# A change to a kernel

A Trainium2 kernel in Tile. Each change is traced through the code before it is run; then its result is given, and at the end why.

## The inputs

From the reference program:

~~~python
D_MODEL = 1024
BATCH = 1
SEQ = 512
DEPTH = 2
GRID_W = 64
CTX_LEN = 256
N_MOD = 6
NORM_EPS = 1e-6
MLA_HEADS = 8
MLA_Q_RANK = 384
MLA_KV_RANK = 256
MLA_NOPE = 64
MLA_ROPE = 32
MLA_V = 64
ROPE_THETA = 10000.0
Q_BLOCK = 128
GDN_HEADS = 4
GDN_DK = 64
GDN_DV = 64
GDN_CONV = 3
GDN_CHUNK = 64
GLA_HEADS = 4
GLA_DK = 32
GLA_DV = 64
GLA_GATE_RANK = 16
GLA_NORMALIZER = 16.0
GLA_CHUNK = 16
FFN_HIDDEN = 2560
FFN_CONV = 3
D_MIX = MLA_HEADS * MLA_V + GDN_HEADS * GDN_DV + GLA_HEADS * GLA_DV
GDN_QKV = GDN_HEADS * (2 * GDN_DK + GDN_DV)
IN_SIZES = (MLA_Q_RANK, MLA_KV_RANK, MLA_ROPE,
            GDN_QKV, GDN_HEADS * GDN_DV, 2 * GDN_HEADS, 2 * GDN_HEADS,
            GLA_HEADS * GLA_DK, GLA_HEADS * GLA_DK, GLA_HEADS * GLA_DV, GLA_HEADS * GLA_DV,
            2 * GLA_GATE_RANK)
IN_SPLITS = tuple(int(s) for s in np.cumsum(IN_SIZES)[:-1])
D_IN_PROJ = sum(IN_SIZES)
kernel_name = 'hybrid_mla_gdn_gla_dit_block'
F32 = jnp.float32
~~~

The reference program's inputs, by name, type and shape:

~~~text
x: float32 [1, 512, 1024]
c: float32 [1, 1024]
ctx: float32 [1, 256, 1024]
c_ctx: float32 [1024]
w_ada: float32 [2, 1024, 6144]
b_ada: float32 [2, 6144]
norm_mix_pre: float32 [2, 1024]
norm_mix_post: float32 [2, 1024]
norm_ffn_pre: float32 [2, 1024]
norm_ffn_post: float32 [2, 1024]
w_in: float32 [2, 1024, 2512]
mla_q_norm: float32 [2, 384]
mla_w_uq: float32 [2, 384, 768]
mla_kv_norm: float32 [2, 256]
mla_w_ukv: float32 [2, 256, 1024]
gdn_conv_w: float32 [2, 3, 768]
gdn_a_log: float32 [2, 2, 4]
gdn_dt_bias: float32 [2, 2, 4]
gdn_norm: float32 [2, 64]
gla_w_gk: float32 [2, 2, 16, 128]
gla_b_gk: float32 [2, 2, 128]
gla_norm: float32 [2, 64]
w_out: float32 [2, 1024, 1024]
ffn_w_in: float32 [2, 1024, 5120]
ffn_b_in: float32 [2, 5120]
ffn_conv_w: float32 [2, 3, 5120]
ffn_conv_b: float32 [2, 5120]
ffn_w_out: float32 [2, 2560, 1024]
~~~

## The kernel

This version passes the check below. Parts that the changes do not touch are left out, as marked.

~~~python
import math
from contextlib import ExitStack, nullcontext
import numpy as np
import concourse.bacc as bacc
import concourse.bass as bass
import concourse.tile as tile
from concourse import mybir
from concourse.bass_utils import run_bass_kernel_spmd
F32 = mybir.dt.float32
F32R = mybir.dt.float32r
U32 = mybir.dt.uint32
AF = mybir.ActivationFunctionType
ALU = mybir.AluOpType
AX = mybir.AxisListType.X
PSUM = bass.MemoryType.PSUM
D = 1024
KT = 8
T = 768
TC = 256
DEPTH = 2
EPS = 1e-6
TCK = dict(schedule_with_timeline_sim=True)
QR, KVR = 384, 256
FH = 2560
NJ = FH // 128
KW = 772
XS, CS = (256, 768), (0, 256)
P_BA, P_G1, P_G2, P_QN, P_KVN, P_CW, P_BGK, P_FBI, P_FCW, P_FCB, P_HN, P_N = \
    0, 48, 56, 64, 67, 69, 87, 89, 129, 249, 289, 291
P_PO, P_N = P_N, P_N + 16
PA = (0, 2, 4, 6)
WP = ()
SQB = 3
PD = 3
PN = 4
SN = (8, 8)
NE = 2
VO = ((0, 2), (0,))
HS, HG, HA, HM, HP = 0, 0, 0, 0, 0
EP = (1, 1)
WO = ((4, 5, 6, 7, 0, 1, 2, 3), (4, 5, 6, 7, 0, 1, 2, 3))
SPF = 0
XT = (2, 0, 1, 0, 1, 0, 1, 0)
LM = 2
MOB = 1
HB = 14
NS = 2
NL = 2
SQ0, MG, PR = 0, 0, 0
ACB, RBB = 4, 2
WB, RB = 3, 2
R3, B3 = 0, 0
NF = 3
_C = {}
# ... lines 55 to 60 left out
C_N = _cn
def constants():
    c = np.zeros((128, C_N), np.float32)
    def put(n, a):
        c[:, _C[n][0]:_C[n][1]] = np.asarray(a, np.float32).reshape(128, -1)
# ... lines 66 to 68 left out
    same = (p[:, None] // 64) == (p[None, :] // 64)
# ... lines 70 to 103 left out
    cs = np.ones((128, T), np.float32)
# ... lines 105 to 111 left out
def drain(g):
    try:
        while True:
            next(g)
    except StopIteration as e:
        return e.value
class Net:
    def __init__(self, nc, tc, a, out, dbg=None, layers=DEPTH):
        self.nc, self.tc, self.a, self.out, self.dbg = nc, tc, a, out, dbg or {}
        self.uid, self.turn, self.ph = 0, {}, 0
        self.tags = "abcd"
        self.layers = layers
        with ExitStack() as es:
            self.es = es
            self.main()
    def nm(self, s):
        self.uid += 1
        return f"{s}_{self.uid}"
    def dump(self, name, ap):
        if name in self.dbg:
            self.nc.sync.dma_start(self.dbg[name], ap)
    def c(self, n):
        lo, hi = _C[n]
        return self.cst[:, lo:hi]
    def fm(self, col, n=1):
        return self.fmt[:, col:col + n]
    def dram(self, shape, tag, bufs=2):
        return self.dr.tile(shape, F32, name=self.nm(tag), tag=tag, bufs=bufs)
    def kt(self, dt=F32, name="k"):
        return self.F1.tile([128, KW], dt, name=self.nm(name), tag="k", bufs=4)
    def keep(self, tag):
        return self.F.tile([128, 512], F32, name=self.nm(tag), tag=tag, bufs=6)
    def ws(self, tag, n=512):
        return self.G.tile([128, n], F32, name=self.nm(tag), tag=tag, bufs=NF)
    def h2(self):
        return self.B.tile([128, 512], F32, name=self.nm("h"), tag="h", bufs=HB)
    def s1(self, pool=None):
        return (pool or self.B).tile([128, 256], F32, name=self.nm("s"), tag="s", bufs=4 if pool is None else 6)
    def bb(self):
        return self.ps.tile([128, 1024], F32, name=self.nm("bb"), tag="bb", bufs=2)
    def ab(self, tags=None):
        tags = tags or self.tags
        self.turn[tags] = n = self.turn.get(tags, -1) + 1
        t = tags[n % len(tags)]
        return self.ps.tile([128, 512], F32, name=self.nm(t), tag=t, bufs=1)
    def split(self, src, hi, lo, eng=None):
        self.nc.scalar.copy(hi, src)
        (eng or self.nc.vector).tensor_tensor(lo, src, hi.bitcast(F32), op=ALU.subtract)
    def raw(self):
        return self.W.tile([128, 1024], F32, name=self.nm("wr"), tag="wr", bufs=3)
    def wsplit(self, src, n=1024):
        raw = self.raw()
        self.nc.sync.dma_start(raw[:, :n], src)
        his, los = [], []
        for o in range(0, n, 512):
            w = min(512, n - o)
            hi = self.W.tile([128, 512], F32R, name=self.nm("wh"), tag="wh", bufs=WB)
            lo = self.W.tile([128, 512], F32R, name=self.nm("wl"), tag="wl", bufs=WB)
            self.split(raw[:, o:o + w], hi[:, :w], lo[:, :w], self.nc.gpsimd if (o // 512, self.ph) in WP else None)
            his.append(hi)
            los.append(lo)
        return his, los
    def mm(self, out, l, r, start, stop):
        self.nc.tensor.matmul(out, l, r, start=start, stop=stop)
    def transpose(self, out, src):
        self.nc.tensor.transpose(out, src, self.c("ident"))
    def fprod(self, ps, wh, wl, xh, xl, segs, nk, order=None, off=256):
        drain(self.fsteps(ps, wh, wl, xh, xl, segs, nk, order, off))
    def fsteps(self, ps, wh, wl, xh, xl, segs, nk, order=None, off=256):
        for a, b in segs:
            o = ps[:, off + a:off + b]
            for n, k in enumerate(order or range(nk)):
                sl = slice((k % 4) * 128, (k % 4 + 1) * 128)
                w1, w0 = wh[k // 4][:, sl], wl[k // 4][:, sl]
                self.mm(o, w0, xh[k][:, a:b], n == 0, False)
                self.mm(o, w1, xl[k][:, a:b], False, False)
                self.mm(o, w1, xh[k][:, a:b], False, n == nk - 1)
                yield
    def pace(self, n):
        while n and self.fill:
            try:
                next(self.fill[0])
                n -= 1
            except StopIteration:
                self.fill.pop(0)
    def rsqrt(self, out, ss, scale, bias):
        self.nc.scalar.activation(out, ss, AF.Sqrt, bias=bias, scale=scale)
        self.nc.vector.reciprocal(out, out)
    def ahead(self, n):
        return self.tc.high_priority(offset=n) if n else nullcontext()
    def small(self, n, tag, bufs=1, dt=F32):
        return self.S.tile([128, n], dt, name=self.nm(tag), tag=tag, bufs=bufs)
    def pool(self, name, side="left"):
        p = self.tc.tile_pool(name=name, bufs=1, side=side)
        return p, p.__enter__()
    @staticmethod
    def close(p):
        p.__exit__(None, None, None)
    def main(self):
        nc, tc, a = self.nc, self.tc, self.a
        ent = self.es.enter_context
        self.S = ent(tc.tile_pool(name="S", bufs=1))
        self.W = ent(tc.tile_pool(name="W", bufs=1))
        self.ps = ent(tc.tile_pool(name="ps", bufs=1, space=PSUM))
        self.dr = ent(tc.tile_pool(name="dr", bufs=1, space=bass.MemoryType.DRAM))
        S = self.S
        self.cT = S.tile([128, 256], F32, name="cTs")
        nc.sync.dma_start(self.cT, a["cT"])
        nc.scalar.activation(self.cT, self.cT, AF.Silu)
        self.cst = S.tile([128, C_N], F32, name="cst")
        self.ones = S.tile([128, 128], F32, name="ones")
        nc.vector.memset(self.ones, 1.0)
        self.eps = S.tile([128, 2], F32, name="eps")
# ... lines 225 to 233 left out
        self.bg = [self.ada(0, (0, 1), lambda: N.tile([128, 1024], F32, name=self.nm("aw"), tag="aw", bufs=8))]
        self.xt = []
        for k in range(KT):
            self.tick(XT[k])
            x = X.tile([128, T], F32, name=self.nm("x"), tag=f"x{k}")
# ... lines 239 to 251 left out
    def open_H(self):
        self.Hp, H = self.pool("H")
        self.hh = [H.tile([128, T], F32R, name=self.nm("hh"), tag=f"hh{k}") for k in range(KT)]
        self.hl = [H.tile([128, T], F32R, name=self.nm("hl"), tag=f"hl{k}") for k in range(KT)]
    def layer(self, l, later):
# ... lines 257 to 278 left out
        Bp, self.B = self.pool("B", "right")
# ... lines 280 to 293 left out
        mh, ml = ([M.tile([128, T], F32R, name=self.nm(z), tag=f"{z}{i}") for i in range(KT)] for z in ("mh", "ml"))
        def mixed(i):
            f = ml[i][:, o:].bitcast(F32)
            nc.sync.dma_start(f, self.mix[i][:, o:])
            self.split(f, mh[i][:, o:], ml[i][:, o:])
# ... lines 299 to 303 left out
        for k in range(KT):
            x = X.tile([128, T], F32, name=self.nm("x"), tag=f"x{k}")
# ... lines 306 to 316 left out
        y = [yl.tile([128, T], F32, name=self.nm("y"), tag=f"y{m}") for m in range(KT)]
# ... lines 318 to 359 left out
    def load_params(self, l):
        nc, a = self.nc, self.a
        self.fmt = self.S.tile([128, P_N], F32, name=self.nm("fmt"), tag="fmt", bufs=2)
        nc.sync.dma_start(self.fmt, a["fm"][l])
        self.row = self.S.tile([128, 16], F32, name=self.nm("row"), tag="row", bufs=2)
        nc.sync.dma_start(self.row, a["rowp"][l].partition_broadcast(128))
        self.wgk = self.S.tile([32, 256], F32, name=self.nm("wgk"), tag="wgk", bufs=1)
        nc.sync.dma_start(self.wgk, a["wgk"][l])
    def coefs(self, s, r):
        nc, m = self.nc, self.modTs[self.l]
        sc, sh = self.small(8, f"msc{r}", 2), self.small(8, f"msh{r}", 2)
        b = self.fm(P_BA + 24 * s, 16)
        nc.vector.tensor_tensor(sh, m[:, 3 * s, :, r], b[:, 0:8], op=ALU.add)
        nc.vector.tensor_tensor(sc, m[:, 3 * s + 1, :, r], b[:, 8:16], op=ALU.add)
        nc.vector.scalar_tensor_tensor(sc, sc, 1.0, self.fm(P_G2 if s else P_G1, 8), op0=ALU.add, op1=ALU.mult)
        return sc, sh
    def gate(self, s):
        nc, m = self.nc, self.modTs[self.l]
        out = []
        for r in range(2):
            g = self.small(8, f"mg{r}", 2)
            nc.vector.tensor_tensor(g, m[:, 3 * s + 2, :, r], self.fm(P_BA + 24 * s + 16, 8), op=ALU.add)
            nc.vector.tensor_tensor(g, g, self.fm(P_PO + 8 * s, 8), op=ALU.mult)
            out.append(g)
        return out
    def tick(self, n):
        for _ in range(n):
            if self.bg:
                try:
                    next(self.bg[0])
                except StopIteration:
                    self.bg.pop(0)
    def ada(self, l, mods, raw=None):
        nc = self.nc
        if l not in self.modTs:
            self.modTs[l] = self.S.tile([128, 6, 8, 2], F32, name=self.nm("modT"), tag="modT", bufs=2)
        for m in mods:
            for h in range(4):
# ... lines 398 to 408 left out
                part = self.W.tile([128, 256], F32, name=self.nm("part"), tag="part", bufs=1)
                nc.scalar.copy(part, pss[:, :256])
                for k in range(2):
                    self.mm(pss[:, 256 + 2 * k:258 + 2 * k], part[:, k * 128:(k + 1) * 128], self.c("sel2"), True, True)
                nc.vector.tensor_copy(self.modTs[l][:, m, 2 * h:2 * h + 2], pss[:, 256:260].rearrange("p (k r) -> p k r", r=2))
                yield
    def rms(self, N, src, a, b, copy=False):
        nc, n = self.nc, b - a
        nt = n // 128
        def tile(tag, bufs):
            return N.tile([128, 512], F32, name=self.nm(tag), tag=tag, bufs=bufs)[:, :n]
# ... lines 420 to 430 left out
        ps = self.ab()
        for t in range(nt):
            for i, z in enumerate(acc):
                self.mm(ps[:, t:t + 1], z[:, t * 128:(t + 1) * 128], self.ones[:, 0:1], i == 0, i == len(acc) - 1)
        r = self.small(4, "rms", 4)[:, :nt]
        self.rsqrt(r, ps[:, :nt], 1.0 / D, self.eps[:, 0:1])
        ps = self.ab()
        for t in range(nt):
            self.mm(ps[:, t * 128:(t + 1) * 128], r[:, t:t + 1].to_broadcast([128, 128]), self.c("ident"), True, True)
        if PR and not copy:
            return ps[:, :n]
# ... lines 442 to 444 left out
    def post(self, N, s, seg, y, g=None):
        nc, (a, b) = self.nc, seg
        g = (g or self.gate(s))[1 if a < 256 else 0]
        rb = self.rms(N, y, a, b)
        for k in range(KT):
            yk, xk = y[k][:, a:b], self.xt[k][:, a:b]
            nc.vector.scalar_tensor_tensor(yk, yk, g[:, k:k + 1], rb, op0=ALU.mult, op1=ALU.mult)
            (nc.vector, nc.gpsimd)[k % 2].tensor_tensor(xk, xk, yk, op=ALU.add)
    def prenorm(self, N, s, seg, rb=None):
# ... lines 454 to 456 left out
        for k in range(KT):
            v = N.tile([128, 512], F32, name=self.nm("v"), tag="sq", bufs=SQB)[:, :b - a]
# ... lines 459 to 468 left out
    def project_in(self, later):
        nc, l, last = self.nc, self.l, self.last
        w = self.a["w_in"][l]
        XC = [XS, CS]
        o = 256 if last else 0
        def fmt(i, segs=XC):
            wh, wl = self.wsplit(w[i])
            ps = self.bb()
            yield from self.fsteps(ps, wh, wl, self.hh, self.hl, segs, KT)
            self.tick(1)
            return ps
        def gate(x):
            for i in range(2):
                ps = yield from fmt(14 + 2 * x + i, self.osegs)
                m = self.kt(name="zg")
                nc.scalar.activation(m[:, o:T], ps[:, 256 + o:], AF.Silu)
                nc.gpsimd.tensor_scalar(m[:, o:T], m[:, o:T], self.fm(P_HN + x), 1.0, op0=ALU.mult, op1=ALU.mult)
                nc.sync.dma_start(self.zd[x][:, i, o:], m[:, o:T])
        def tok(pool, tag):
            return pool.tile([128, 6, 256], F32, name=self.nm(tag), tag=tag)
        def misc():
# ... lines 490 to 495 left out
            for a, b in XC:
                self.mm(ps[:, 256 + a:256 + b], self.c("selkr"), self.misc[:, a:b], True, True)
            nc.scalar.copy(cse[:, :T], ps[:, 256:])
            nc.sync.dma_start(self.krope, cse[:, :T])
# ... lines 500 to 502 left out
            for d in range(2):
                ps = self.bb()
                for a, b in XC:
                    self.mm(ps[:, 256 + a:256 + b], self.wgk[:, d * 128:(d + 1) * 128], self.misc[0:32, a:b], True, True)
                e, m = self.kt(name="e")[:, :T], self.kt(name="m")[:, :T]
                bias = self.fm(P_BGK + d)
# ... lines 509 to 512 left out
                nc.gpsimd.tensor_tensor(e, e, m, op=ALU.subtract)
                self.spd.append(self.dram([128, T], f"sp{d}"))
                nc.sync.dma_start(self.spd[d], e)
            if not SPF:
# ... lines 517 to 522 left out
        def gdn(m):
            dst = dsts[m]
            for i in range(2):
# ... lines 526 to 528 left out
                for a, b in segs:
                    nt, t0 = (b - a) // 128, a // 128
                    pt = self.ab()
                    for t in range(nt):
                        c = a + t * 128 + (2 if a else 0)
                        self.transpose(pt[:, t * 128:(t + 1) * 128], y[:, c:c + 128])
                    pv = pt[:, :nt * 128].rearrange("p (t c) -> p t c", c=128)
                    nc.scalar.copy(dst[:, t0:t0 + nt, i * 128:(i + 1) * 128], pv)
                    if m != 1:
                        sq = self.F2.tile([128, 512], F32, name=self.nm("sq"), tag="sq", bufs=2)
# ... lines 539 to 542 left out
        def projections():
# ... lines 544 to 566 left out
            for lst, n, base, pcol, segs, oo in ((self.ckv, 2, 9, P_KVN, XC, 0), (self.cq, 3, 11, P_QN, self.osegs, o)):
                s0 = None
                for i in range(n):
# ... lines 570 to 574 left out
                    nc.sync.dma_start(d[:, oo:], g[:, oo:T])
                    lst.append(d)
                    if s0 is not None:
                        nc.gpsimd.tensor_tensor(sq[:, oo:T], s0[:, oo:T], sq[:, oo:T], op=ALU.add)
# ... lines 579 to 581 left out
                for t in tl:
                    self.mm(ps[:, t:t + 1], s0[:, t * 128:(t + 1) * 128], self.ones[:, 0:1], True, True)
                ro = 0 if n == 2 else 6
                self.rsqrt(self.rr[:, ro + tl[0]:ro + 6], ps[:, tl[0]:6], 1.0 / (128 * n), self.eps[:, 0:1])
# ... lines 586 to 598 left out
        before = [gdn(1)] if last else [gdn(1), gate(0)]
# ... lines 600 to 610 left out
    def gdn_gates(self):
        nc, l = self.nc, self.l
        ab = self.small(96, "abt")
# ... lines 614 to 620 left out
        ab = ab.rearrange("p (t e) -> p t e", e=16)
        av, bv = ab[:, :, 0:8], ab[:, :, 8:16]
        sh = [128, 6, 8]
        def sm(tag):
            return self.small(48, tag).rearrange("p (t e) -> p t e", e=8)
        z, e, g = sm("gz"), sm("ge"), sm("gg")
        nc.vector.tensor_tensor(z, av, self.row[:, 8:16].unsqueeze(1).to_broadcast(sh), op=ALU.add)
        nc.scalar.activation(e, z, AF.Abs)
        nc.scalar.activation(e, e, AF.Exp, scale=-1.0)
# ... lines 630 to 632 left out
        nc.scalar.activation(na, self.row[:, 0:8], AF.Exp)
        nc.vector.scalar_tensor_tensor(g, g, -1.0, na.unsqueeze(1).to_broadcast(sh), op0=ALU.mult, op1=ALU.mult)
        self.beta = be = sm("gb")
        nc.scalar.activation(be, bv, AF.Exp, scale=-1.0)
        nc.vector.tensor_scalar(be, be, 1.0, None, op0=ALU.add)
        nc.vector.reciprocal(be, be)
        ps = self.ab()
        cc = ps[:, 0:48].rearrange("p (t e) -> p t e", e=8)
        self.mm(cc[:, :, 0:4], self.c("triF"), g[:, :, 0:4], True, True)
        self.mm(cc[:, :, 4:8], self.c("triR"), g[:, :, 4:8], True, True)
        self.mm(ps[:, 48:96], self.c("bd64"), g.rearrange("p t e -> p (t e)"), True, True)
        self.gc = gc = sm("gc")
        nc.vector.tensor_copy(gc, cc)
# ... lines 646 to 652 left out
        for src, dst in ((eg, self.egs), (ek, self.eks)):
            for c in range(2):
                hs = slice(64 * c, 64 * c + 64)
                nc.gpsimd.tensor_copy(dst[hs].rearrange("p (t c) h -> p t c h", c=2)[:, :, c], src[hs, :, 0:4])
                for t in range(6):
                    n = self.rstep(2 * t + c)
                    nc.gpsimd.tensor_copy(dst[hs, n], src[hs, t, 4:8])
        gm = self.small(96, "gm").rearrange("p (c t e) -> p c t e", c=2, e=8)
        for c in range(2):
            nc.gpsimd.tensor_scalar(gm[:, c], g, self.c("pc")[:, c:c + 1], 1.0, op0=ALU.mult, op1=ALU.mult)
        ps = self.ab()
        gmv = gm.rearrange("p c t (x h) -> p (c t x) h", h=2)
        for h2 in range(2):
            self.mm(ps[64 * h2:64 * h2 + 64, 0:48], self.ones[:, 0:64], gmv[:, :, h2], True, True)
        self.gl = self.small(48, "gl", 2)
        nc.scalar.activation(self.gl, ps[:, :48], AF.Exp)
        self.gl = self.gl.rearrange("p (c t d x) -> p c t d x", c=2, t=6, d=2)
    @staticmethod
    def rstep(c):
        return 3 - c if c < 4 else 15 - c
# ... lines 673 to 685 left out
    def padded(self, u, ps, segs, bias=None, off=256):
# ... lines 687 to 698 left out
    def gdn_prep(self, qtok, ssv):
# ... lines 700 to 705 left out
        self.KQ, self.AT, self.TT = [None] * 6, [None] * 6, [None] * 6
        for n, t in enumerate((0, 1, 2, 5, 3, 4)):
            nx = 1 if (last and t < 2) else 2
            self.gt = "bcd"[n % NF]
            ps = self.ab(self.gt)
            for x in range(nx):
                z = (self.ktok, qtok)[x][:, t]
                zv = z.rearrange("p (h d) -> p h d", d=64)
                nc.gpsimd.tensor_tensor(zv, zv, ssv[:, x, t].unsqueeze(2).to_broadcast([128, 4, 64]), op=ALU.mult)
                for i in range(2):
                    self.transpose(ps[:, (2 * i + x) * 128:(2 * i + x + 1) * 128], z[:, i * 128:(i + 1) * 128])
# ... lines 717 to 720 left out
    def bd(self, out, src, mask, eng=None):
        n = src.shape[1]
        s = src.unsqueeze(2).to_broadcast([128, n, 4, 32])
        m = mask.unsqueeze(1).unsqueeze(3).to_broadcast([128, n, 4, 32])
        (eng or self.nc.vector).tensor_tensor(out.rearrange("p (e q j) -> p e q j", e=n, q=4), s, m, op=ALU.mult)
    def gdn_tile(self, t):
# ... lines 727 to 730 left out
        KQ = self.KQ[t]
        gct = self.gc[:, t].unsqueeze(2).to_broadcast([128, 8, 64])
        E = self.ws("e")
        Ev = E.rearrange(v8, e=8)
        nc.gpsimd.tensor_tensor(Ev, self.c("I64").unsqueeze(1).to_broadcast([128, 8, 64]), gct, op=ALU.mult)
        ps = self.ab(self.gt)
        self.mm(ps, self.c("bd64"), E, True, True)
        nc.vector.tensor_tensor(Ev, ps.rearrange(v8, e=8), gct, op=ALU.subtract)
        nc.scalar.activation(E, E, AF.Abs)
        nc.scalar.activation(E, E, AF.Exp, scale=-1.0)
        E4 = E.rearrange(v4, d=2, h=4)
        L = self.ws("l")
        L4 = L.rearrange(v4, d=2, h=4)
        b4 = [128, 2, 4, 64]
        bt = self.beta[:, t].rearrange("p (d h) -> p d h", d=2).unsqueeze(3).to_broadcast(b4)
        mL, mA = (self.c(z).rearrange("p (d j) -> p d j", d=2).unsqueeze(2).to_broadcast(b4) for z in ("mL", "mA"))
        nc.gpsimd.tensor_tensor(L4, mL, bt, op=ALU.mult)
        nc.gpsimd.tensor_tensor(L4, L4, E4, op=ALU.mult)
        if need_o:
            A = self.AT[t] = self.keep("at")
            nc.gpsimd.tensor_tensor(A.rearrange(v4, d=2, h=4), mA, E4, op=ALU.mult)
        ny = 2 if need_o else 1
        for h2 in range(2):
            gv = self.ab(self.gt)[:, :256].rearrange("p (x y j) -> p x y j", x=2, y=2)
            hs = slice(64 * h2, 64 * h2 + 64)
            for x in range(2):
                for c in range(2):
                    cs = slice(c * 64, c * 64 + 64)
                    self.mm(gv[64 * c:64 * c + 64, x, :ny], KQ[hs, x, 0, cs], KQ[hs, x, :ny, cs], True, True)
            def hv(z):
                return z.rearrange("p (d x y j) -> p d x y j", d=2, x=2, y=2)[:, :, :, h2]
            bc = [128, 2, 2, 64]
            nc.vector.tensor_tensor(hv(L), hv(L), gv[:, :, 0].unsqueeze(1).to_broadcast(bc), op=ALU.mult)
            if need_o:
                nc.vector.tensor_tensor(hv(A), hv(A), gv[:, :, 1].unsqueeze(1).to_broadcast(bc), op=ALU.mult)
        Le = L.rearrange(v8, e=8)
        mb = self.c("mb")
        b32 = [128, 8, 32]
        Q = self.ws("s", 256)
        Qv = Q.rearrange(v8, e=8)
        nc.vector.tensor_scalar(Qv, Le[:, :, 0:32], mb[:, 0:1], None, op0=ALU.mult)
        nc.vector.scalar_tensor_tensor(Qv, Le[:, :, 32:64], mb[:, 1:2], Qv, op0=ALU.mult, op1=ALU.add)
        def products(out, lhs, rhs):
            for e in range(8):
                for q in range(4):
                    r = slice(32 * q, 32 * q + 32)
                    self.mm(out(r, e), lhs[r, e], rhs(r, e), True, True)
            self.pace(PN)
        Rv = self.ws("r").rearrange("p (e y j) -> p e y j", e=8, y=2)
        nc.vector.transpose(Rv[:, :, 0], Qv)
        nc.vector.tensor_tensor(Rv[:, :, 1], self.c("I32").unsqueeze(1).to_broadcast(b32), Rv[:, :, 0], op=ALU.subtract)
        for st in range(5):
            end = st == 4
            ps = self.ab(self.gt)
            pv = ps.rearrange("p (e y j) -> p e y j", e=8, y=2)
            ys = slice(0, 1) if st == 0 else slice(1, 2) if end else slice(0, 2)
            products(lambda r, e: pv[r, e, ys], Qv, lambda r, e: Rv[r, e, ys])
            if st:
                nc.vector.tensor_tensor(Rv[:, :, 1], pv[:, :, 1], Rv[:, :, 1], op=ALU.add)
            if not end:
                nc.scalar.copy(Rv[:, :, 0], pv[:, :, 0])
            nc.vector.transpose(Qv, Rv[:, :, 1] if end else pv[:, :, 0])
        Vv = Rv[:, :, 1]
        ps = self.ab(self.gt)
        yv = ps[:, :256].rearrange(v8, e=8)
        xv = ps[:, 256:].rearrange(v8, e=8)
        Y = self.ws("y", 256)
        Yv = Y.rearrange(v8, e=8)
        rows = [slice(32 * q, 32 * q + 32) for q in range(4)]
        ds = [slice(0, 4), slice(4, 8)]
        for h in range(4):
            for q in range(4):
                d = 1 - q % 2
                e = 4 * d + h
                self.mm(yv[rows[q - 1 + 2 * d], e], Le[rows[q], e, 32 * d:32 * d + 32], Vv[rows[q], e], True, True)
        TT = self.TT[t] = self.keep("tt")
        Te = TT.rearrange(v8, e=8)
        nc.vector.tensor_scalar(Te[:, :, 0:32], Vv, mb[:, 0:1], None, op0=ALU.mult)
        nc.vector.tensor_scalar(Te[:, :, 32:64], Vv, mb[:, 1:2], None, op0=ALU.mult)
        for q in range(4):
            d = ds[q % 2]
            (nc.scalar.copy if q < 2 else nc.vector.tensor_copy)(Yv[rows[q], d], yv[rows[q], d])
        for h in range(4):
            for q in range(4):
                e = 4 * (q % 2) + h
                self.mm(xv[rows[q], e], Qv[rows[q], e], Yv[rows[q], e], True, True)
        for q in range(4):
            d = ds[q % 2]
# ... lines 819 to 821 left out
            else:
                nc.vector.tensor_scalar(o, xv[rows[q], d], -1.0, None, op0=ALU.mult)
        nc.gpsimd.tensor_tensor(Te, Te, self.beta[:, t].unsqueeze(2).to_broadcast([128, 8, 64]), op=ALU.mult)
    def gdn_scan(self):
        nc, l, last = self.nc, self.l, self.last
        Sb = self.C.tile([128, 2, 2, 128], F32, name=self.nm("Sb"), tag="Sb")
# ... lines 828 to 831 left out
        def s1():
            return self.s1(self.C)
        for n in range(12):
            ch = (n, self.rstep(n))
            need_o = not (last and n < 4)
            half = [slice(64 * (c % 2), 64 * (c % 2) + 64) for c in ch]
            ks = self.ab("bc")
            for y in range(2 if need_o else 1):
                for d in range(2):
                    c = ch[d]
                    for x in range(2):
                        self.mm(ks[half[d], y * 256 + x * 128:y * 256 + x * 128 + 128],
                                self.KQ[c // 2][:, x, y, half[d]], Sb[:, d, x], True, True)
            eg = self.egs[:, n].unsqueeze(2).to_broadcast(b4)
            r, v = s1(), s1()
            for d in range(2):
                nc.scalar.copy(v[half[d]], self.vtok[half[d], ch[d] // 2])
            nc.vector.tensor_tensor(r.rearrange(h4, h=4), ks[:, :256].rearrange(h4, h=4), eg, op=ALU.mult)
            nc.vector.tensor_tensor(r, v, r, op=ALU.subtract)
            self.pace(SN[0])
            vp = self.ab("bc")
            for d in range(2):
                for h in range(4):
                    e = d * 4 + h
                    self.mm(vp[half[d], h * 64:(h + 1) * 64], self.TT[ch[d] // 2][half[d], e * 64:(e + 1) * 64],
                            r[half[d], h * 64:(h + 1) * 64], True, True)
            self.pace(SN[1])
            vs = s1()
            nc.vector.tensor_tensor(vs.rearrange(h4, h=4), vp[:, :256].rearrange(h4, h=4),
                                    self.eks[:, n].unsqueeze(2).to_broadcast(b4), op=ALU.mult)
            for d in range(2):
                t, hf = ch[d] // 2, ch[d] % 2
                up = self.ab("bc")
                for h in range(4):
                    x, h2 = h // 2, h % 2
                    self.mm(up[64 * h2:64 * h2 + 64, x * 64:x * 64 + 64], self.ktok[half[d], t, h * 64:(h + 1) * 64],
                            vs[half[d], h * 64:(h + 1) * 64], True, True)
                g = self.gl[:, hf, t, d].unsqueeze(2).to_broadcast([128, 2, 128])
                nc.gpsimd.tensor_tensor(Sb[:, d], Sb[:, d], g, op=ALU.mult)
                for h2 in range(2):
                    ps = slice(64 * h2, 64 * h2 + 64)
                    o = Sb[ps, d, :, 64 * h2:64 * h2 + 64]
                    nc.vector.tensor_tensor(o, o, up[ps, :128].rearrange("p (x j) -> p x j", x=2), op=ALU.add)
            if need_o:
                m = (3 if n < 4 else 15) - n
                vn, tq = s1(), s1()
                nc.vector.tensor_tensor(tq.rearrange(h4, h=4), ks[:, 256:].rearrange(h4, h=4), eg, op=ALU.mult)
                if m < n:
                    nc.gpsimd.tensor_tensor(tq, tq, ost[m], op=ALU.add)
                nc.scalar.copy(vn, vp[:, :256])
                op = self.ab("bc")
                for d in range(2):
                    for h in range(4):
                        e = d * 4 + h
                        self.mm(op[half[d], h * 64:(h + 1) * 64], self.AT[ch[d] // 2][half[d], e * 64:(e + 1) * 64],
                                vn[half[d], h * 64:(h + 1) * 64], True, True)
                if m > n:
                    ost[n] = self.C.tile([128, 256], F32, name=self.nm("ost"), tag="ost", bufs=4)
                    nc.vector.tensor_tensor(ost[n], tq, op[:, :256], op=ALU.add)
                    continue
                nc.vector.tensor_tensor(tq, tq, op[:, :256], op=ALU.add)
                if n % 2 == 0:
                    lo = min(n, m) - 1
                    pieces = [(lo * 64, lo * 64 + 256)] if n < 10 else [(256, 384), (640, 768)]
                    zt = self.gates(0, pieces)
                first = (4 if n >= 10 else lo) if n % 2 == 0 else first
                pos = [c - first if c - first < 4 else c - first - 4 for c in (n, m)]
                self.head_out(tq, zt, [64 * pos[(hf - n) % 2] for hf in range(2)], 0)
                if n % 2:
                    self.ungates(zt, 0, pieces)
    def gates(self, i, pieces):
        zt = (self.B if i else self.C).tile([128, 2, 256], F32, name=self.nm("zt"), tag="zt", bufs=2)
        o = 0
        for a, b in pieces:
            self.nc.sync.dma_start(zt[:, :, o:o + b - a], self.zd[i][:, :, a:b])
            o += b - a
        return zt
    def ungates(self, zt, i, pieces):
        o = 0
        for a, b in pieces:
            self.nc.sync.dma_start(self.md[i][:, :, a:b], zt[:, :, o:o + b - a])
            o += b - a
    def head_out(self, o, zt, cols, i):
        nc = self.nc
        y, ss = self.s1(None if i else self.C), self.small(4, f"hss{i}", 4)
        nc.scalar.activation(y, o, AF.Square)
        nc.vector.reduce_sum(ss, y.rearrange("p (h j) -> p h j", h=4), axis=AX)
        self.rsqrt(ss, ss, 1.0 / 64, self.eps[:, 0:1])
        ov = o.rearrange("p (h j) -> p h j", h=4)
        nc.gpsimd.tensor_tensor(ov, ov, ss.unsqueeze(2).to_broadcast([128, 4, 64]), op=ALU.mult)
        ps = self.ab("cd" if i else "bc")
        for x in range(2):
            self.transpose(ps[:, x * 128:(x + 1) * 128], o[:, x * 128:(x + 1) * 128])
        pv = ps[:, :256].rearrange("p (x c) -> p x c", x=2)
        for hf in range(2):
            m = zt[:, :, cols[hf]:cols[hf] + 64]
            nc.vector.tensor_tensor(m, pv[:, :, hf * 64:(hf + 1) * 64], m, op=ALU.mult)
    def gla(self):
        nc, last = self.nc, self.last
        SC = -1.0 / 16
        c64 = "p (c j) -> p c j"
        ident, hm, hp = self.c("ident"), self.c("hm"), self.c("mb")
        St = self.B.tile([128, 2, T], F32, name=self.nm("St"), tag="St")
        self.gv = self.B.tile([128, 6, 256], F32, name=self.nm("gv"), tag="gv")
        nc.sync.dma_start(self.gv, self.gvd)
        nc.gpsimd.memset(St[:, 0, 0:64], 0.0)
        nc.gpsimd.memset(St[:, 1, 192:256], 0.0)
        gl = self.small(24, "glgl")
        tot = self.small(24, "gtot")
        for a, b in (CS, XS):
            n, nt = b - a, (b - a) // 128
            nch, ch0, t0 = n // 64, a // 64, a // 128
            def seg():
                return self.h2()[:, :n]
            def load(d):
                z = seg()
                nc.sync.dma_start(z[:d.shape[0]], d[:, a:b])
                return z
            gk = load(self.gkd)
            gq = None if last and a == 0 else load(self.gqd)
            rm = seg()
            nc.gpsimd.memset(rm, 1.0)
            nc.gpsimd.memset(rm.rearrange(c64, j=64)[:, :, 0:1], 0.0)
            cum = []
            for d in range(2):
                e, s = load(self.spd[d]), seg()
                nc.vector.tensor_tensor_scan(s, rm, e, 0.0, ALU.mult, ALU.add)
                td = tot[:, d * 12 + ch0:d * 12 + ch0 + nch]
                nc.vector.tensor_copy(td.unsqueeze(2), s.rearrange(c64, j=64)[:, :, 63:64])
                nc.scalar.activation(gl[:, d * 12 + ch0:d * 12 + ch0 + nch], td, AF.Exp, scale=SC)
                if d:
                    nc.vector.tensor_tensor(s, s, e, op=ALU.subtract)
                cum.append(s)
            Bf, Er = cum
            t3 = [128, nch, 64]
            def totb(d):
                return tot[:, d * 12 + ch0:d * 12 + ch0 + nch].unsqueeze(2).to_broadcast(t3)
            for d in range(2):
                k = seg()
# ... lines 971 to 975 left out
                nc.gpsimd.tensor_tensor(k, k, gk, op=ALU.mult)
                ps = self.ab("cd")
                for i in range(nt):
                    self.transpose(ps[:, i * 128:(i + 1) * 128], k[:, i * 128:(i + 1) * 128])
                kt = seg()
                nc.scalar.copy(kt, ps[:, :n])
                U = self.h2()
                for c in range(2):
                    hs = slice(64 * c, 64 * c + 64)
                    ps = self.ab("cd")
                    for i in range(nt):
                        for h in range(4):
                            self.mm(ps[32 * h:32 * h + 32, i * 64:(i + 1) * 64], kt[hs, i * 128 + 32 * h:i * 128 + 32 * h + 32],
                                    self.gv[hs, t0 + i, h * 64:(h + 1) * 64], True, True)
                    nc.scalar.copy(U[:, c * 256:c * 256 + nt * 64], ps[:, :nt * 64])
                steps = range(4) if a == 0 else range(4, 11)
                for st in steps:
                    c = st if d == 0 else self.rstep(st)
                    nx = st + 1 if d == 0 else self.rstep(st + 1)
                    u = (c % 2) * 256 + (c // 2 - t0) * 64
                    nc.vector.scalar_tensor_tensor(St[:, d, nx * 64:(nx + 1) * 64], St[:, d, c * 64:(c + 1) * 64],
                                                   gl[:, d * 12 + c:d * 12 + c + 1], U[:, u:u + 64],
                                                   op0=ALU.mult, op1=ALU.add)
            if last and a == 0:
                continue
            qd = []
            for d in range(2):
                q = seg()
                if d == 0:
                    nc.scalar.activation(q, Bf, AF.Exp, scale=SC)
                else:
                    nc.vector.tensor_tensor(q.rearrange(c64, j=64), totb(1), Er.rearrange(c64, j=64), op=ALU.subtract)
                    nc.scalar.activation(q, q, AF.Exp, scale=SC)
                nc.gpsimd.tensor_tensor(q, q, gq, op=ALU.mult)
                qd.append(q)
            def two():
                t = self.B.tile([128, 1024], F32, name=self.nm("q2"), tag="q2", bufs=3)
                return t[:, :2 * n].rearrange("p (y c) -> p y c", y=2)
            qm = two()
            for y in range(2):
                nc.gpsimd.tensor_scalar(qm[:, y], gq, hp[:, y:y + 1], 1.0, op0=ALU.mult, op1=ALU.mult)
            A = self.B.tile([128, 1024], F32, name=self.nm("A"), tag="A")
            nc.gpsimd.memset(A, 0.0)
            for li, w in enumerate((32, 16, 8, 4, 2, 1, 0)):
                x = self.B.tile([128, 1024], F32, name=self.nm("x"), tag="x", bufs=2)
                xq, kk = x[:, :n], x[:, n:2 * n]
                if w:
                    Bv, Ev, q4, k4 = (z.rearrange("p (m y s) -> p m y s", y=2, s=w) for z in (Bf, Er, xq, kk))
                    sh = [128, n // (2 * w), w]
                    bm = Bv[:, :, 0, w - 1:w].to_broadcast(sh)
                    em = Ev[:, :, 1, 0:1].to_broadcast(sh)
                    nc.vector.tensor_tensor(q4[:, :, 1], Bv[:, :, 1], bm, op=ALU.subtract)
                    nc.vector.tensor_tensor(q4[:, :, 0], em, Ev[:, :, 0], op=ALU.subtract)
                    nc.vector.tensor_tensor(k4[:, :, 0], bm, Bv[:, :, 0], op=ALU.subtract)
                    nc.vector.tensor_tensor(k4[:, :, 1], Ev[:, :, 1], em, op=ALU.subtract)
                    nc.scalar.activation(x[:, :2 * n], x[:, :2 * n], AF.Exp, scale=SC)
                    nc.gpsimd.tensor_tensor(kk, kk, gk, op=ALU.mult)
                else:
                    nc.scalar.mul(kk, gk, 2.0)
                mk = self.c("glam")[:, li * 64:(li + 1) * 64].bitcast(U32).unsqueeze(1).to_broadcast([128, 2 * nt, 64])
                bq = qm
                if w:
                    bq = two()
                    for y in range(2):
                        (nc.vector, nc.gpsimd)[y].tensor_tensor(bq[:, y], qm[:, y], xq, op=ALU.mult)
                for x in range(2):
                    ps = self.ab("cd")
                    pv = ps[:, :nt * 128].rearrange("p (i y j) -> p i y j", y=2, j=64)
                    rs = slice(64 * x, 64 * x + 64)
                    for i in range(nt):
                        for c in range(2):
                            cs = slice(i * 128 + c * 64, i * 128 + c * 64 + 64)
                            self.mm(pv[64 * c:64 * c + 64, i], kk[rs, cs], bq[rs, :, cs], True, True)
                    nc.vector.copy_predicated(A[:, x * 512:x * 512 + nt * 128].rearrange("p (e j) -> p e j", j=64), mk,
                                              ps[:, :nt * 128].rearrange("p (e j) -> p e j", j=64))
            for i in range(nt):
                t, sl = t0 + i, slice(i * 128, (i + 1) * 128)
                pieces = [(a + i // 2 * 256, a + i // 2 * 256 + 256)]
                if i % 2 == 0:
                    zt = self.gates(1, pieces)
                bs = []
                for d in range(2):
                    b_ = self.h2()
                    bv = b_.rearrange("p (c h j) -> p c h j", c=2, h=4)
                    for c in range(2):
                        cs = (2 * t + c) * 64
                        nc.gpsimd.tensor_tensor(bv[:, c], St[:, d, cs:cs + 64].unsqueeze(1).to_broadcast([128, 4, 64]),
                                                hm.unsqueeze(2).to_broadcast([128, 4, 64]), op=ALU.mult)
                    bs.append(b_)
                ps = self.ab("cd")
                for c in range(2):
                    hs = slice(64 * c, 64 * c + 64)
                    for d in range(2):
                        self.mm(ps[hs, :256], qd[d][:, sl][:, hs], bs[d][:, c * 256:(c + 1) * 256], d == 0, d == 1)
                    for h in range(4):
                        self.mm(ps[hs, 256 + h * 64:256 + (h + 1) * 64], A[hs, h // 2 * 512 + i * 128 + h % 2 * 64:h // 2 * 512 + i * 128 + h % 2 * 64 + 64],
                                self.gv[hs, t, h * 64:(h + 1) * 64], True, True)
                o = self.s1()
                nc.scalar.copy(o, ps[:, :256])
                nc.vector.tensor_tensor(o, o, ps[:, 256:], op=ALU.add)
                p0 = 128 * (i % 2)
                self.head_out(o, zt, [p0, p0 + 64], 1)
                if i % 2:
                    self.ungates(zt, 1, pieces)
    def mla_project(self, A1):
        nc, l, last = self.nc, self.l, self.last
        XC = [XS, CS]
        o = 256 if last else 0
        ident = self.c("ident")
        def at(tag, bufs, dt=F32, n=T):
            return A1.tile([128, n], dt, name=self.nm(tag), tag=tag, bufs=bufs)
        rkb = at("tab", 1)
        cqh, cql = ([at("cq" + z, 3, F32R) for _ in range(3)] for z in "hl")
# ... lines 1089 to 1098 left out
        ps = self.bb()
        for t in range(6):
            dk = at("dk", 2, n=128)
            nc.gpsimd.tensor_scalar(dk, ident, rk[:, t:t + 1], 1.0, op0=ALU.mult, op1=ALU.mult)
            self.mm(ps[:, 256 + t * 128:384 + t * 128], self.ones, dk, True, True)
        nc.scalar.copy(rkb, ps[:, 256:])
        self.Kd, self.Qd = [], []
        for p in range(4):
# ... lines 1107 to 1112 left out
            nc.sync.dma_start(d, f)
            self.Kd.append(d)
        for e in range(2):
            rope = at("tab", 1)
            nc.sync.dma_start(rope, self.a["rope"][e])
            for p in range(4):
# ... lines 1119 to 1124 left out
                nc.sync.dma_start(d[:, o:], f[:, o:])
                self.Qd.append(d)
        self.sets, self.qs = [None, None], {}
        self.pair(self.A0, 0)
        self.V = []
        wh, wl = self.wsplit(self.a["w_uv"][l])
        for t in range(6):
            ps = self.ab()
            ts = slice(t * 128, (t + 1) * 128)
            for k in range(2):
                self.mm(ps, kvl[k][:, ts], wh[k], k == 0, False)
                self.mm(ps, kvh[k][:, ts], wl[k], False, False)
                self.mm(ps, kvh[k][:, ts], wh[k], False, k == 1)
            v = self.A.tile([128, 512], F32, name=self.nm("V"), tag=f"V{t}")
            nc.scalar.mul(v, ps, rk[:, t:t + 1])
            self.V.append(v)
    def pair(self, pool, p):
        nc, i, o = self.nc, p % 2, 256 if self.last else 0
        pool = self.A0 if i == 0 else pool
        nope = (slice(0, 64), slice(64, 128))
        def at(tag):
            return pool.tile([128, T], F32R, name=self.nm(tag), tag=tag)
        def raw(d, o):
            f = self.raw()
            nc.sync.dma_start(f[:, o:T], d[:, o:])
            return f
        f = raw(self.Kd[p], 0)
        if self.sets[i] is None:
            K = self.sets[i] = [[at(f"K{i}{e}{z}") for z in range(2)] for e in range(2)]
            kr = raw(self.krope, 0)
            for e in range(2):
                rs = nope[1 - e]
                self.split(kr[rs, :T], K[e][0][rs], K[e][1][rs])
        K = self.sets[i]
        for e in range(2):
            rs = nope[e]
            self.split(f[rs, :T], K[e][0][rs], K[e][1][rs])
        self.qs[p] = Q = []
        for e in range(2):
            f = raw(self.Qd[4 * e + p], o)
            qh, ql = at(f"Q{i}{e}h"), at(f"Q{i}{e}l")
            self.split(f[:, o:T], qh[:, o:], ql[:, o:])
            Q.append((qh, ql))
    def attention(self, A2, pairs, mh=None, ml=None, mixed=None):
        nc, l, last = self.nc, self.l, self.last
        XC = [XS, CS]
        o = 256 if last else 0
        ident = self.c("ident")
        def at(tag, bufs, dt=F32, n=T):
            return A2.tile([128, n], dt, name=self.nm(tag), tag=tag, bufs=bufs)
        for p in pairs:
            if p:
                self.pair(A2, p)
            Q, K = self.qs[p], self.sets[p % 2]
            mo = at("mo", MOB)
            for t in self.otiles:
                ts = slice(t * 128, (t + 1) * 128)
                segs = XC if t >= 2 else [CS]
                nk = 6 if t >= 2 else 2
                w = nk * 128
                PT, dgs = [], []
                for e in range(2):
                    ps = self.bb()
                    for x, (q_, k_) in enumerate(((1, 0), (0, 1), (0, 0))):
                        for a, b in segs:
                            self.mm(ps[:, 256 + a:256 + b], Q[e][q_][:, ts], K[e][k_][:, a:b], x == 0, x == 2)
# ... lines 1191 to 1194 left out
                    P = at("P", 4)
                    nc.scalar.activation(P[:, :w], sc, AF.Exp, bias=st[:, 0:1], scale=self.srq[:, t:t + 1], accum_out=st[:, 1:2])
                    nc.vector.reciprocal(st[:, 1:2], st[:, 1:2])
                    dg = at("dg", 4, n=128)
                    nc.gpsimd.tensor_scalar(dg, ident, st[:, 1:2], 1.0, op0=ALU.mult, op1=ALU.mult)
                    dgs.append(dg)
                    pt = at("PT", 4)
                    for j0 in range(0, nk, 4):
# ... lines 1203 to 1208 left out
                        else:
                            nc.scalar.copy(pt[:, j0 * 128:j1 * 128], tp[:, :(j1 - j0) * 128])
                    PT.append(pt)
                po = self.ab()
                for j in range(nk):
# ... lines 1214 to 1216 left out
                for e in range(2):
                    self.mm(po[64 * e:64 * e + 64, 128:256], self.ones[:, :64], dgs[e], True, True)
                rd = at("rd", RB, n=128)
                nc.scalar.copy(rd, po[:, 128:256])
# ... lines 1221 to 1227 left out
    def ffn(self, U, ys, tail):
        nc, l, a = self.nc, self.l, self.a
        g, fmt = {}, self.fmt
        def ut(tag, bufs):
            return U.tile([128, KW], F32, name=self.nm(tag), tag=tag, bufs=bufs)
        def start(i, ps, off, seg):
            wh, wl = self.wsplit(a["ffn_w_in"][l, i])
            self.fprod(ps, wh, wl, self.hh, self.hl, [seg], KT, None, off)
        def hidden(j, segs, begun=None):
# ... lines 1237 to 1239 left out
            for i in (j, NJ + j):
# ... lines 1241 to 1253 left out
                nc.vector.scalar_tensor_tensor(yv, u[:, lo + 2:lo + 2 + n], cw[2], yv, op0=ALU.mult, op1=ALU.add)
                z.append(y)
                self.tick(1)
            nc.scalar.activation(z[1][:, lo:hi], z[1][:, lo:hi], AF.Silu)
            nc.vector.tensor_tensor(z[0][:, lo:hi], z[0][:, lo:hi], z[1][:, lo:hi], op=ALU.mult)
            if j not in g:
                g[j] = [U.tile([128, T], F32R, name=self.nm("g"), tag=t, bufs=5) for t in ("gh", "gl")]
# ... lines 1261 to 1280 left out
        for j in range(NJ):
            if NS <= j:
                hidden(j, [XS] if j >= ne else self.osegs, begun if self.last and j < NL else None)
            elif self.last:
                if j == 0:
                    begun = {}
                    for n in range(NL):
                        for i in (n, NJ + n):
                            begun[i] = (self.bb(), 256) if len(begun) < 2 else (self.ab("cd"), -256)
                            start(i, *begun[i], self.rounds[0])
                hidden(j, self.osegs, begun if j < NL else None)
# ... lines 1292 to 1306 left out
def pack(inputs):
    f = {k: np.asarray(v) for k, v in inputs.items()}
    L = DEPTH
# ... lines 1310 to 1315 left out
    def fmj(a):
        return a.reshape(L, -1, 128).transpose(0, 2, 1)
# ... lines 1318 to 1320 left out
    out["fm"] = np.concatenate([fmj(f["b_ada"]), fmj(f["norm_mix_pre"]), fmj(f["norm_ffn_pre"]), fmj(f["mla_q_norm"]),
                                fmj(f["mla_kv_norm"]), cw, f["gla_b_gk"].transpose(0, 2, 1), fmj(f["ffn_b_in"]), fcw,
                                fmj(f["ffn_conv_b"]), np.stack([np.tile(f[n], (1, 2)) for n in ("gdn_norm", "gla_norm")], 2),
# ... lines 1324 to 1330 left out
    o = np.cumsum([0, 384, 256, 32, 768, 256, 8, 8, 128, 128, 256, 256, 32])
    cq, ckv, kr, qkv, z, a, b, gq, gk, gv, gg, lr = (w[:, :, o[i]:o[i + 1]] for i in range(12))
    rp = rope_perm()
    misc = np.concatenate([lr, a, b, np.zeros_like(a), np.zeros_like(a), kr, kr[:, :, rp]], 2)
    fmw = np.concatenate([misc, qkv[:, :, perm], gk, gq, ckv, cq, z, gg, gv], 2)
    n = fmw.shape[2] // 128
    out["w_in"] = fmw.reshape(L, 8, 128, n, 128).transpose(0, 3, 2, 1, 4).reshape(L, n, 128, 1024)
# ... lines 1338 to 1350 left out
def rope_perm():
    return np.concatenate([np.arange(8, 16), np.arange(0, 8), np.arange(24, 32), np.arange(16, 24)])
def kernel(**inputs):
    arrays = pack(inputs)
    nc = bacc.Bacc("TRN2", target_bir_lowering=False, num_devices=1)
    a = {n: nc.dram_tensor(f"in_{n}", v.shape, mybir.dt.from_np(v.dtype), kind="ExternalInput").ap() for n, v in arrays.items()}
    out = nc.dram_tensor("out", (D, 512), F32, kind="ExternalOutput").ap()
    with tile.TileContext(nc, **TCK) as tc:
        Net(nc, tc, a, out)
    r = run_bass_kernel_spmd(nc, [{f"in_{n}": v for n, v in arrays.items()}], core_ids=[0])
    return np.ascontiguousarray(r.results[0]["out"].T).reshape(1, 512, D)
~~~

## The check

Each version is built for the chip and then run in the instruction-level simulator with its race detector on. The run must end, and the outputs must be finite and agree with the reference within bounds. A version can fail by a data race, a semaphore race, a deadlock, NaN or inf, wrong values, a read of memory that it has not written, or a refusal by the build. The simulator fills memory that was never written with NaN and refuses most reads of bytes that still belong to an earlier tile. Tile gives a tile its slot at its first write; tiles of one tag take their slots in the order in which the code first writes them, while other ready work may be reordered; a deadlock over slots is found when the kernel is built.

## Change 1, to the kernel above

~~~diff
--- before.py
+++ after.py
@@ -930,7 +930,7 @@
         nc, last = self.nc, self.last
         SC = -1.0 / 16
         c64 = "p (c j) -> p c j"
-        ident, hm, hp = self.c("ident"), self.c("hm"), self.c("mb")
+        ident = self.c("ident")
         St = self.B.tile([128, 2, T], F32, name=self.nm("St"), tag="St")
         self.gv = self.B.tile([128, 6, 256], F32, name=self.nm("gv"), tag="gv")
         nc.sync.dma_start(self.gv, self.gvd)
@@ -1008,12 +1008,6 @@
                     nc.scalar.activation(q, q, AF.Exp, scale=SC)
                 nc.gpsimd.tensor_tensor(q, q, gq, op=ALU.mult)
                 qd.append(q)
-            def two():
-                t = self.B.tile([128, 1024], F32, name=self.nm("q2"), tag="q2", bufs=3)
-                return t[:, :2 * n].rearrange("p (y c) -> p y c", y=2)
-            qm = two()
-            for y in range(2):
-                nc.gpsimd.tensor_scalar(qm[:, y], gq, hp[:, y:y + 1], 1.0, op0=ALU.mult, op1=ALU.mult)
             A = self.B.tile([128, 1024], F32, name=self.nm("A"), tag="A")
             nc.gpsimd.memset(A, 0.0)
             for li, w in enumerate((32, 16, 8, 4, 2, 1, 0)):
@@ -1033,19 +1027,19 @@
                 else:
                     nc.scalar.mul(kk, gk, 2.0)
                 mk = self.c("glam")[:, li * 64:(li + 1) * 64].bitcast(U32).unsqueeze(1).to_broadcast([128, 2 * nt, 64])
-                bq = qm
+                bq = gq
                 if w:
-                    bq = two()
-                    for y in range(2):
-                        (nc.vector, nc.gpsimd)[y].tensor_tensor(bq[:, y], qm[:, y], xq, op=ALU.mult)
+                    bq = xq
+                    nc.vector.tensor_tensor(xq, xq, gq, op=ALU.mult)
                 for x in range(2):
                     ps = self.ab("cd")
                     pv = ps[:, :nt * 128].rearrange("p (i y j) -> p i y j", y=2, j=64)
-                    rs = slice(64 * x, 64 * x + 64)
                     for i in range(nt):
-                        for c in range(2):
-                            cs = slice(i * 128 + c * 64, i * 128 + c * 64 + 64)
-                            self.mm(pv[64 * c:64 * c + 64, i], kk[rs, cs], bq[rs, :, cs], True, True)
+                        for y in range(2):
+                            rs = slice(64 * x + 32 * y, 64 * x + 32 * y + 32)
+                            for c in range(2):
+                                cs = slice(i * 128 + c * 64, i * 128 + c * 64 + 64)
+                                self.mm(pv[64 * c:64 * c + 64, i, y], kk[rs, cs], bq[rs, cs], True, True)
                     nc.vector.copy_predicated(A[:, x * 512:x * 512 + nt * 128].rearrange("p (e j) -> p e j", j=64), mk,
                                               ps[:, :nt * 128].rearrange("p (e j) -> p e j", j=64))
             for i in range(nt):
@@ -1053,21 +1047,17 @@
                 pieces = [(a + i // 2 * 256, a + i // 2 * 256 + 256)]
                 if i % 2 == 0:
                     zt = self.gates(1, pieces)
-                bs = []
-                for d in range(2):
-                    b_ = self.h2()
-                    bv = b_.rearrange("p (c h j) -> p c h j", c=2, h=4)
+                ps = self.ab("cd")
+                for h in range(4):
+                    rs = slice(32 * h, 32 * h + 32)
+                    for d in range(2):
+                        for c in range(2):
+                            hs = slice(64 * c, 64 * c + 64)
+                            cs = (2 * t + c) * 64
+                            self.mm(ps[hs, h * 64:(h + 1) * 64], qd[d][rs, sl][:, hs], St[rs, d, cs:cs + 64], d == 0, d == 1)
+                for h in range(4):
                     for c in range(2):
-                        cs = (2 * t + c) * 64
-                        nc.gpsimd.tensor_tensor(bv[:, c], St[:, d, cs:cs + 64].unsqueeze(1).to_broadcast([128, 4, 64]),
-                                                hm.unsqueeze(2).to_broadcast([128, 4, 64]), op=ALU.mult)
-                    bs.append(b_)
-                ps = self.ab("cd")
-                for c in range(2):
-                    hs = slice(64 * c, 64 * c + 64)
-                    for d in range(2):
-                        self.mm(ps[hs, :256], qd[d][:, sl][:, hs], bs[d][:, c * 256:(c + 1) * 256], d == 0, d == 1)
-                    for h in range(4):
+                        hs = slice(64 * c, 64 * c + 64)
                         self.mm(ps[hs, 256 + h * 64:256 + (h + 1) * 64], A[hs, h // 2 * 512 + i * 128 + h % 2 * 64:h // 2 * 512 + i * 128 + h % 2 * 64 + 64],
                                 self.gv[hs, t, h * 64:(h + 1) * 64], True, True)
                 o = self.s1()
~~~

### Trace

1. The hunks, in order, all inside `gla`.
- Hunk 1 drops the names `hm` and `hp`; no buffer is touched.
- Hunk 2 removes `two()`, tag `q2` of pool `B`, and the masked copy `qm`.
- Hunk 3a makes `bq` either `gq` or `xq`, with `xq` multiplied by `gq` in place on VectorE. The score matmuls now contract over 32 partitions, `rs = slice(64 * x + 32 * y, ...)`, into `pv[..., i, y]` of one `self.ab("cd")` tile per `x`.
- Hunk 3b removes `bs` (tag `h`). The state matmuls read `qd[d][rs, sl]` and `St[rs, d, ...]` with `rs = slice(32 * h, 32 * h + 32)` and write `ps[hs, h * 64:(h + 1) * 64]`. The `A` matmuls move to a loop of their own.

2. Names. Is `hm` or `hp` still used? `hp` appeared only in the `qm` loop and `hm` only in the `bs` loop, and both loops are removed. `two()` has no caller left.

3. Removed tiles and their waits. Tag `q2` vanishes and tag `h` loses two tiles per `i`, so slot demand falls. `gq` was already read up to the `qm` loop. It is now read through `li = 6`, and no `h` tile is first written between the `qd` loop and the end of the segment, so nothing waits on its slot there. The GpSimd writes of `bv` stood between the `St` updates on VectorE and the matmuls. The matmuls now read `St` directly, a read after write on a tile, which Tile tracks.

4. The in-place product. For `w = 32`, `n = 512`, `xq = x[:, :512]` is written in full by the two `q4` subtractions and the `Exp` over `x[:, :2 * n]`. It is then multiplied by `gq`, of shape [128, 512]. Both SBUF inputs start at partition 0. For `w = 0`, `xq` is unwritten and unread, because `bq = gq`. `gq` is `None` only when `last and a == 0`, and that case leaves by `continue` earlier. This part closes.

5. Values of the score matmuls. The old contraction ran over 64 partitions with `qm[:, y]` masked by `hp[:, y]`. The definition of `mb` is left out. Its use in `gdn_tile`, where `mb[:, 0:1]` selects `Le[:, :, 0:32]` and `mb[:, 1:2]` selects `Le[:, :, 32:64]`, fits a mask of alternate 32-partition groups. With that mask the new 32-row contraction gives the same sums. The shapes fit: `kk[rs, cs]` is [32, 64], `bq[rs, cs]` is [32, 64], and the output is [64, 64]. Operand starts are 0, 32, 64 and 96.

6. PSUM access of the score matmuls. `ab` returns [128, 512] fp32, 2048 bytes per partition, which is one bank. The first trip has `l = 0`, segment `CS`, `nt = 2`, `li = 0`, `x = 0`, `i = 0`:
- `y = 0, c = 0`: operand rows 0-31, output partitions 0-63, columns 0-63.
- `y = 0, c = 1`: rows 0-31, partitions 64-127, columns 0-63.
- `y = 1, c = 0`: rows 32-63, partitions 0-63, columns 64-127.
- `y = 1, c = 1`: rows 32-63, partitions 64-127, columns 64-127.

At `i = 1` the rows return to 0-31 with columns 128-191. For `x = 1` the rows are 64-95 and 96-127 in the other bank. The last trip, `nt = 4`, `i = 3`, `y = 1`, writes columns 448-511.

So the first and third matmul come from different row tiles and write quadrants 0 and 1 of the same bank. What orders them? Nothing is issued between them except another matmul, and they touch disjoint columns, so no data dependency joins them. These two TensorE instructions get queue order only from Tile, and that does not cover writes from different row tiles of one tiling mode into the same bank and quadrants.

The Trainium skill, page "TensorE: Matmul & The Clock Gate", states that matmuls start and end in program order, but that those in distinct row groups run concurrently, starting about 4 ns apart. The Trainium skill, page "PSUM — Partial Sum Buffer", states that different row tiles may not access one bank at once and that software must synchronize them. It measured the collision error at four or more fp32 columns per matmul, and these write 64.

The old loop kept `rs` fixed for the whole `ps` tile, one row tile per bank. The new one alternates. This is a bank conflict.

7. Does the passing code contradict this? `products` in `gdn_tile` uses four row tiles into one bank, but output partitions `r` equal operand rows `r`, so each row tile has a quadrant to itself within one call. The `yv` loop maps `q = 0..3` to output rows 1, 0, 3, 2, again one quadrant per row tile. The `U` loop takes a fresh `ps` for each `hs`, and `gdn_tile` takes a fresh `gv` for each `h2`. None puts two row tiles back to back on one bank and quadrant, so step 6 stands.

8. Accumulation flags of the state matmuls. For `h = 0`, `d = 0, c = 0` starts on partitions 0-63 and clears the bits of quadrants 0-1. Then `c = 1` starts on quadrants 2-3, which leaves the first group's bits alone. The two `d = 1` matmuls add. At `h = 1` the start clears bits only, after `h = 0` has finished, and the data of columns 0-63 stays. `h = 3` ends at column 255. The `A` matmuls start afterwards on columns 256-511 and break no open group. The sums are right.

9. Bank access of the state matmuls. `h = 0` uses rows 0-31 and `h = 1` rows 32-63, both writing partitions 0-63 and 64-127 of the same bank. `h = 2` and `h = 3` follow in the same way. After `h = 3` (rows 96-127, partitions 64-127 last), the `A` matmul with `c = 0` uses rows 0-63 on partitions 0-63, a quadrant pair that rows 96-127 wrote two instructions earlier. This repeats the fault of step 6.

10. Reads of `St`. The columns are those the removed loop read, `cs = (2 * t + c) * 64`. For `d = 0` chunk 0 is memset and chunks 1-11 are written by steps 0-10. For `d = 1` chunk 3 is memset, then 2, 1, 0, 11, then 10 down to 4. Every chunk is written on all 128 partitions before its read.

11. Weighing. Names, shapes, slots, written bytes and accumulation flags all close, and the values would match given the mask reading of step 5. The fault met first is in step 6: in layer 0, segment `CS`, level `w = 32`, rows 0-31 and rows 32-63 write the same bank and quadrants with only queue order between them. It is present on every schedule, since TensorE issues them in the order written. Step 9 comes later. The forecast is a PSUM bank conflict reported as a data race.

Verdict before the run: it fails with a data race (chance of passing: 10 in 100).

### Result

The version failed with a data race.

~~~text
PsumBankConflict: PSUM bank conflict (core 0): PE WRITE(c_900_5627) and the earlier PE WRITE(c_900_5627) both use PSUM bank 2, partitions 0-31, and nothing orders them: the earlier instruction is PE instruction #3415 and engine PE is only synchronized with PE instructions through #3403. PSUM collision: two Tensor Engine matmuls from different row tiles (stationary operands at SBUF partitions 0 and 32, tiling mode 32x64) write the same PSUM bank quadrant (partitions 0-63 and 0-63) without ordering. The PE array runs different row tiles of one tiling mode concurrently; on trn2 this is NRT error 1004 (PSUM_COLLISION) at 4 or more fp32 columns per matmul and silently wrong sums at 1-2 columns.
Prior Instruction I-5628 :  PE Matmult wait:S[Activation_49]>=387 out=[dt.float32@c_900_5627_set:[[512, 64], [1, 64]]] in=[dt.float32@x_899_5619_set:[[1024, 32], [1, 64]], dt.float32@x_899_5619_set+256:[[1024, 32], [1, 64]]] start_tensor_calc=True stop_tensor_calc=True tile_size=(32, 64) tile_position=(0, 0) 
Current Instruction I-5630 :  PE Matmult out=[dt.float32@c_900_5627_set+64:[[512, 64], [1, 64]]] in=[dt.float32@x_899_5619_set+32768:[[1024, 32], [1, 64]], dt.float32@x_899_5619_set+33024:[[1024, 32], [1, 64]]] start_tensor_calc=True stop_tensor_calc=True tile_size=(32, 64) tile_position=(32, 0) 
~~~

## Trying a fix

Step 6 found it: I-5628 and I-5630 are its first and third matmul, operand rows 0 and 32, columns 0 and 64 of `c_900_5627` in bank 2. Each row tile needs its own PSUM tile, evacuated before reuse; step 9's state matmuls need the same.

~~~diff
--- before.py
+++ after.py
@@ -1027,5 +1027,5 @@
                 else:
                     nc.scalar.mul(kk, gk, 2.0)
-                mk = self.c("glam")[:, li * 64:(li + 1) * 64].bitcast(U32).unsqueeze(1).to_broadcast([128, 2 * nt, 64])
+                mk = self.c("glam")[:, li * 64:(li + 1) * 64].bitcast(U32).unsqueeze(1).to_broadcast([128, nt, 64])
                 bq = gq
                 if w:
@@ -1033,14 +1033,14 @@
                     nc.vector.tensor_tensor(xq, xq, gq, op=ALU.mult)
                 for x in range(2):
-                    ps = self.ab("cd")
-                    pv = ps[:, :nt * 128].rearrange("p (i y j) -> p i y j", y=2, j=64)
-                    for i in range(nt):
-                        for y in range(2):
-                            rs = slice(64 * x + 32 * y, 64 * x + 32 * y + 32)
+                    Av = A[:, x * 512:x * 512 + nt * 128].rearrange("p (i y j) -> p i y j", y=2, j=64)
+                    for y in range(2):
+                        ps = self.ab("cd")
+                        pv = ps[:, :nt * 64].rearrange("p (i j) -> p i j", j=64)
+                        rs = slice(64 * x + 32 * y, 64 * x + 32 * y + 32)
+                        for i in range(nt):
                             for c in range(2):
                                 cs = slice(i * 128 + c * 64, i * 128 + c * 64 + 64)
-                                self.mm(pv[64 * c:64 * c + 64, i, y], kk[rs, cs], bq[rs, cs], True, True)
-                    nc.vector.copy_predicated(A[:, x * 512:x * 512 + nt * 128].rearrange("p (e j) -> p e j", j=64), mk,
-                                              ps[:, :nt * 128].rearrange("p (e j) -> p e j", j=64))
+                                self.mm(pv[64 * c:64 * c + 64, i], kk[rs, cs], bq[rs, cs], True, True)
+                        nc.vector.copy_predicated(Av[:, :, y], mk, pv)
             for i in range(nt):
                 t, sl = t0 + i, slice(i * 128, (i + 1) * 128)
@@ -1048,6 +1048,7 @@
                 if i % 2 == 0:
                     zt = self.gates(1, pieces)
-                ps = self.ab("cd")
+                o = self.s1()
                 for h in range(4):
+                    ps = self.ab("cd")
                     rs = slice(32 * h, 32 * h + 32)
                     for d in range(2):
@@ -1055,13 +1056,13 @@
                             hs = slice(64 * c, 64 * c + 64)
                             cs = (2 * t + c) * 64
-                            self.mm(ps[hs, h * 64:(h + 1) * 64], qd[d][rs, sl][:, hs], St[rs, d, cs:cs + 64], d == 0, d == 1)
+                            self.mm(ps[hs, :64], qd[d][rs, sl][:, hs], St[rs, d, cs:cs + 64], d == 0, d == 1)
+                    nc.scalar.copy(o[:, h * 64:(h + 1) * 64], ps[:, :64])
+                ps = self.ab("cd")
                 for h in range(4):
                     for c in range(2):
                         hs = slice(64 * c, 64 * c + 64)
-                        self.mm(ps[hs, 256 + h * 64:256 + (h + 1) * 64], A[hs, h // 2 * 512 + i * 128 + h % 2 * 64:h // 2 * 512 + i * 128 + h % 2 * 64 + 64],
+                        self.mm(ps[hs, h * 64:(h + 1) * 64], A[hs, h // 2 * 512 + i * 128 + h % 2 * 64:h // 2 * 512 + i * 128 + h % 2 * 64 + 64],
                                 self.gv[hs, t, h * 64:(h + 1) * 64], True, True)
-                o = self.s1()
-                nc.scalar.copy(o, ps[:, :256])
-                nc.vector.tensor_tensor(o, o, ps[:, 256:], op=ALU.add)
+                nc.vector.tensor_tensor(o, o, ps[:, :256], op=ALU.add)
                 p0 = 128 * (i % 2)
                 self.head_out(o, zt, [p0, p0 + 64], 1)
~~~

Each 32-row group now fills a PSUM tile alone, and the tag's next tile waits for the copy that drains it, so no two row tiles meet in one bank unordered. The `A` matmuls keep their two row tiles in disjoint quadrants. Four banks for `bb` and four for `a` to `d` stay as before. The risks left are the strided `copy_predicated` view and the masks whose definitions are left out; both look sound. Chance of passing: 87 in 100.

The patched version passed the check.

The run confirms the build, freedom from reported races and values within bounds; the patched version was not run on a chip. The patch cures the fault and keeps the unmasked 32-row operands. It takes four `copy_predicated` per level and four `nc.scalar.copy` per `i`. The forecast's "no two row tiles meet in one bank unordered" is false: the `A` matmuls do, in disjoint quadrants. The state hunks were not tested alone.

## Why change 1 failed

The deciding rule is in the message and in the Trainium skill, page "PSUM — Partial Sum Buffer": different row tiles of one tiling mode must not write one bank quadrant without ordering, even at disjoint columns. At 64 columns the chip raises error 1004, so a chip would meet the fault too.

Before the change, `rs = slice(64 * x, 64 * x + 64)` stayed fixed for a whole score tile, and the heads were kept apart by the masked `qm` along the free dimension. The state matmuls contracted over all 128 rows, so they had a single row tile.

The trace in hindsight. Step 6 decided it, and it also named segment `CS` rightly. The failing run shows nothing of the values in step 5, because values were never compared there. The patched version keeps the 32-row contraction and its values agree, which supports the mask reading for `mb`. The conflict among the state matmuls in step 9 was not run in its failing form, since the check stopped earlier. Its last case goes beyond the rule: it pairs a 32-row state matmul of `h = 3` with a 64-row `A` matmul and calls that the fault of step 6, while the message states the rule for row tiles of one tiling mode. The patched version puts the two in separate PSUM tiles, so its pass does not settle that case.

To carry over. When a change narrows a matmul contraction to a slice of the partitions, list the operand start partition and the output bank and quadrants of every matmul that no wait separates, not only of neighbours: here the first and the third collided. Two row tiles of one tiling mode writing one bank quadrant without ordering collide even at disjoint columns.
